# A change to a kernel

A Trainium2 kernel in Tile for eight cores. Each change is traced through the code before it is run; then its result is given, and at the end why.

## The inputs

From the reference program:

~~~python
D_MODEL = 1024
BATCH = 1
SEQ = 256
DEPTH = 1
HEAD_DIM = 64
NSA_HEADS = 8
NSA_KV_GROUPS = 2
NSA_REP = NSA_HEADS // NSA_KV_GROUPS
CMP_BLOCK = 32
CMP_STRIDE = 16
CMP_HIDDEN = 128
SLC_BLOCK = 64
SLC_TOP = 16
NSA_WINDOW = 512
NSA_QBLOCK = 64
FORCE_SCORE = 1.0e4
DIL_CONFIGS = ((128, 1), (512, 4), (2048, 16))
DIL_GROUPS = 3
DIL_HEADS_PER_GROUP = 4
DIL_HEADS = DIL_GROUPS * DIL_HEADS_PER_GROUP
DIL_QBLOCK = 128
D_FF = 2816
CONV_WIDTH = 3
RMS_EPS = 1e-6
NEG_INF = -1e30
D_IN = (NSA_HEADS * HEAD_DIM + 6 * NSA_KV_GROUPS * HEAD_DIM + 3 * NSA_HEADS
        + 3 * DIL_HEADS * HEAD_DIM + 2 * D_MODEL)
kernel_name = "hybrid_nsa_dilated_gated_merge"
_drawn_inputs = setup_float32
def setup_float32(seed: int = 0) -> dict:
    key = jax.random.key(0)
    ks = jax.random.split(key, 20)
    f = jnp.float32
    dh = HEAD_DIM
    def nrm(k, shape, scale):
        return jax.random.normal(k, shape, f) * scale
    return {
        "x": jax.random.normal(ks[0], (BATCH, SEQ, D_MODEL), f),
        "g_mix": 1.0 + nrm(ks[1], (DEPTH, D_MODEL), 0.01),
        "w_in": nrm(ks[2], (DEPTH, D_MODEL, D_IN), D_MODEL ** -0.5),
        "pe_cmp_k": nrm(ks[3], (DEPTH, CMP_BLOCK, dh), 0.1),
        "w_cmp_k1": nrm(ks[4], (DEPTH, CMP_BLOCK * dh, CMP_HIDDEN), (CMP_BLOCK * dh) ** -0.5),
        "w_cmp_k2": nrm(ks[5], (DEPTH, CMP_HIDDEN, dh), CMP_HIDDEN ** -0.5),
        "pe_cmp_v": nrm(ks[6], (DEPTH, CMP_BLOCK, dh), 0.1),
        "w_cmp_v1": nrm(ks[7], (DEPTH, CMP_BLOCK * dh, CMP_HIDDEN), (CMP_BLOCK * dh) ** -0.5),
        "w_cmp_v2": nrm(ks[8], (DEPTH, CMP_HIDDEN, dh), CMP_HIDDEN ** -0.5),
        "w_proj_nsa": nrm(ks[9], (DEPTH, NSA_HEADS * dh, D_MODEL), (NSA_HEADS * dh) ** -0.5),
        "w_proj_dil": nrm(ks[10], (DEPTH, DIL_HEADS_PER_GROUP * dh, D_MODEL), (DIL_HEADS_PER_GROUP * dh) ** -0.5),
        "w_out": nrm(ks[11], (DEPTH, D_MODEL, D_MODEL), D_MODEL ** -0.5),
        "g_ffn": 1.0 + nrm(ks[12], (DEPTH, D_MODEL), 0.01),
        "w_up": nrm(ks[13], (DEPTH, D_MODEL, 2 * D_FF), D_MODEL ** -0.5),
        "conv_w": nrm(ks[14], (DEPTH, CONV_WIDTH, D_FF), CONV_WIDTH ** -0.5),
        "conv_b": nrm(ks[15], (DEPTH, D_FF), 0.01),
        "w_down": nrm(ks[16], (DEPTH, D_FF, D_MODEL), D_FF ** -0.5),
        "g_final": 1.0 + nrm(ks[17], (D_MODEL,), 0.01),
    }
def setup_float32(seed=0):
    import zlib
    import numpy as np
    out = dict(_drawn_inputs(seed))
    spreads = {}
    factors = {'g_mix': 8.0,
     'pe_cmp_k': 8.0,
     'pe_cmp_v': 9.743,
     'g_ffn': 30.866,
     'conv_b': 41.613,
     'g_final': 33.064}
    for name, (base, spread) in spreads.items():
        noise = np.random.default_rng([zlib.crc32(name.encode()), seed]).standard_normal(out[name].shape)
        drawn = base * np.exp(spread * noise) if base else spread * noise
        out[name] = __import__('jax').numpy.asarray(drawn.astype(out[name].dtype))
    for name, factor in factors.items():
        out[name] = (out[name] * factor).astype(out[name].dtype)
    return out
def setup_inputs():
    return {k: jnp.asarray(v).astype(jnp.bfloat16) for k, v in setup_float32(0).items()}
~~~

## The kernel

This version passes the check below.

~~~python
import ml_dtypes
import numpy as np
import concourse.bass as bass
from concourse import mybir
BF = mybir.dt.bfloat16
FH = mybir.dt.float16
F32 = mybir.dt.float32
ACTF = mybir.ActivationFunctionType
ALU = mybir.AluOpType
AX = mybir.AxisListType
GROUPS = [list(range(8))]
BIG = 1.0e30
EPS = 1e-6
DIL = ((128, 1), (512, 4), (2048, 16))
DBASE = 1304
def input_shard_spec():
    ax = ("core_a", "core_b", "hbm")
    return {
        "w_cmp_k1": (None, ax[1:], None),
        "w_cmp_v1": (None, ax[1:], None),
        "pe_cmp_k": (None, ax[1:], None),
        "pe_cmp_v": (None, ax[1:], None),
        "w_proj_nsa": (None, None, ax),
        "w_proj_dil": (None, None, ax),
        "w_out": (None, None, ax),
        "g_ffn": (None, ax),
        "w_down": (None, None, ax),
        "g_final": (ax,),
    }
def _tables():
    q = np.arange(128)[:, None]
    k = np.arange(256)[None, :]
    d = 128 + q - k
    mc = np.where(d >= 0, d, BIG)
    md = np.zeros((2, 128, 3, 256))
    for s in range(2):
        d = 128 * s + q - k
        for g, (w, r) in enumerate(DIL):
            md[s, :, g] = np.where((d >= 0) & (d % r == 0) & (d <= w), d, BIG)
    mcmp = np.full((128, 2, 32), BIG)
    cval = np.zeros((128, 4))
    for i in range(2):
        for t in range(2):
            dd = 128 * t + q - (16 * np.arange(15)[None, :] + 31)
            mcmp[:, t, :15] = np.where(dd >= 0, dd, BIG)
            cval[:, 2 * i + t] = np.where(128 * t + q[:, 0] >= 31, 0.25, 0.0)
    tab = np.zeros((8, 128, 20), np.float32)
    dil_sl = (2.0 ** (-8.0 * np.arange(1, 13) / 12)).astype(np.float32).reshape(3, 4)
    for c in range(8):
        p = c // 2
        for i in range(2):
            tab[c, :, i] = -(2.0 ** -(2 * p + i + 1))
        for g in range(3):
            tab[c, :, 2 + g] = -dil_sl[g, p]
        tab[c, :, 8:12] = cval
        for j in range(4):
            tab[c, 32 * j:32 * j + 32, 13 + 2 * (j % 2) + j // 2] = 0.5
        tab[c, :, 12] = 0.125 if c < 3 else 1.0
    b = ml_dtypes.bfloat16
    return mc.astype(b), md.astype(b), mcmp.astype(b), tab
def kernel(tc, ins, outs):
    nc = tc.nc
    V, A, T, G, S = nc.vector, nc.scalar, nc.tensor, nc.gpsimd, nc.sync
    out = outs[0]
    mc_np, md_np, mcmp_np, tab_np = _tables()
    mc_d = nc.inline_tensor(mc_np, name="t_mc")
    md_d = nc.inline_tensor(md_np, name="t_md")
    mcmp_d = nc.inline_tensor(mcmp_np, name="t_mcmp")
    tab_d = nc.inline_tensor(tab_np, name="t_tab")
    idh_d = nc.inline_tensor(np.eye(128).astype(np.float16), name="t_idh")
    pid = S.partition_id()
    pp = pid // 2
    ss = pid % 2
    gg = pid // 4
    pid_pe = T.partition_id()
    ss_pe = pid_pe % 2
    pid_g = G.partition_id()
    ss_g = pid_g % 2
    pid_v = V.partition_id()
    gg_v = pid_v // 4
    ss_v = pid_v % 2
    coff_v = (pid_v % 4) * 8
    with tc.sbuf_pool(name="sb", bufs=1) as sb, tc.psum_pool(name="ps", bufs=1) as psp:
        def st(name, shape, dt=BF):
            return sb.tile(shape, dt, name=name)
        def ps(shape, dt=F32, tag="ps", bufs=5):
            return psp.tile(shape, dt, name=tag, tag=tag, bufs=bufs)
        def ld(name, shape, src, dt=BF, eng=S):
            t = st(name, shape, dt)
            eng.dma_start(out=t[:], in_=src)
            return t
        xin = ins["x"][0].rearrange("(t p) d -> p t d", p=128)
        win = ins["w_in"][0].rearrange("(p k) c -> p k c", p=128)
        x_sb = st("x_sb", [128, 2, 1024])
        S.dma_start(out=x_sb[:, 0, :], in_=xin[:, 0, :])
        A.dma_start(out=x_sb[:, 1, :], in_=xin[:, 1, :])
        eps = st("eps", [128, 1], F32)
        V.memset(eps[:], EPS)
        dmy = st("dmy", [128, 8], F32)
        A.activation(dmy[:, 0:1], eps[:], ACTF.Sqrt)
        idh = ld("idh", [128, 128], idh_d[:, :], FH, A)
        gmix_b = ld("gmix_b", [128, 8], ins["g_mix"][0].rearrange("(p k) -> p k", p=128), BF, A)
        wcb = st("wcb", [128, 8, 2, 64])
        S.dma_start(out=wcb[:, :, 0, :], in_=win[:, :, bass.ds(512 + gg * 64, 64)])
        S.dma_start(out=wcb[:, :, 1, :], in_=win[:, :, bass.ds(640 + gg * 64, 64)])
        tab = ld("tab", [128, 20], tab_d[bass.ds(pid, 1), :, :].rearrange("o p c -> (o p) c"), F32)
        wblk = st("wblk", [128, 8, 256])
        for h in range(2):
            S.dma_start(out=wblk[:, 4 * h:4 * h + 4, :], in_=win[:, 4 * h:4 * h + 4, bass.ds(DBASE + pid * 256, 256)])
        pe_b = st("pe_b", [8, 128])
        for kv, n in enumerate("kv"):
            S.dma_start(out=pe_b[:, 64 * kv:64 * kv + 64], in_=ins[f"pe_cmp_{n}"][0])
        w1 = st("w1", [128, 8, 128])
        for kv, n in enumerate("kv"):
            S.dma_start(out=w1[64 * kv:64 * kv + 64, :, :], in_=ins[f"w_cmp_{n}1"][0].rearrange("(l d) c -> d l c", d=64))
        wk = ld("wk", [128, 8, 64], win[:, :, bass.ds(768 + ss * 256 + gg * 64, 64)])
        wq = st("wq", [128, 8, 128])
        for h in range(2):
            S.dma_start(out=wq[:, 4 * h:4 * h + 4, :], in_=win[:, 4 * h:4 * h + 4, bass.ds(pp * 128, 128)])
        mc = ld("mc", [128, 256], mc_d[:, :])
        md = st("md", [128, 3, 256])
        S.dma_start(out=md[:], in_=md_d[bass.ds(ss, 1), :, :, :].rearrange("o p g k -> (o p) g k"))
        w2 = {n: ld("w2" + n, [128, 64], ins[f"w_cmp_{n}2"][0]) for n in "kv"}
        mcmp = ld("mcmp", [128, 2, 32], mcmp_d[:, :, :])
        def after(dma, what):
            tc.add_manual_dep(dma.ins, what.ins.name, mybir.DependencyInfo(mybir.DependencyClass.Sync, mybir.DependencyReason.DATA),
                              reason="late load")
        wvg = st("wvg", [128, 8, 134])
        wm = st("wm", [128, 8, 2, 128])
        cwr = st("cwr", [4, 352])
        wupA = [[st(f"wupA{h}{j}", [128, 4, 256]) for j in range(2)] for h in range(2)]
        wupB = [st(f"wupB{j}", [128, 8, 96]) for j in range(2)]
        wupi = ins["w_up"][0].rearrange("(k p) c -> p k c", p=128)
        def load_a2(h, j, i):
            k = 4 * h + 2 * i
            return S.dma_start(out=wupA[h][j][:, 2 * i:2 * i + 2, :], in_=wupi[:, k:k + 2, bass.ds(2816 * j + pid * 256, 256)])
        def load_a(h, j):
            return S.dma_start(out=wupA[h][j][:], in_=wupi[:, 4 * h:4 * h + 4, bass.ds(2816 * j + pid * 256, 256)])
        def load_b(j):
            return S.dma_start(out=wupB[j][:], in_=wupi[:, :, bass.ds(2816 * j + 2048 + pid * 96, 96)])
        wo = st("wo", [128, 8, 128])
        wo_src = ins["w_out"][0].rearrange("(p k) c -> p k c", p=128)
        def loads_mid(what):
            late = []
            def lda(t, src):
                late.append(S.dma_start(out=t, in_=src))
            lda(wvg[:, :, 128:134], win[:, :, bass.ds(1280 + pp * 6, 6)])
            lda(wvg[:, :, 0:64], win[:, :, bass.ds(896 + ss * 256 + gg * 64, 64)])
            lda(wvg[:, :, 64:128], win[:, :, bass.ds(DBASE + 2048 + pp * 64, 64)])
            for j in (1, 0):
                for h in range(2):
                    lda(wm[:, 4 * h:4 * h + 4, j, :], win[:, 4 * h:4 * h + 4, bass.ds(3608 + 1024 * j + pid * 128, 128)])
            wdl = st("wdl", [64, 4, 128])
            wna = st("wna", [128, 4, 128])
            gffn_b = st("gffn_b", [128, 1])
            lda(gffn_b[:], ins["g_ffn"][0].rearrange("(p o) -> p o", o=1))
            lda(wdl[:], ins["w_proj_dil"][0].rearrange("(k p) c -> p k c", p=64))
            lda(wna[:], ins["w_proj_nsa"][0].rearrange("(k p) c -> p k c", p=128))
            for h in range(2):
                lda(wo[:, 4 * h:4 * h + 4, :], wo_src[:, 4 * h:4 * h + 4, :])
            late.append(load_a(0, 0))
            for c, o in ((slice(0, 256), bass.ds(pid * 256, 256)), (slice(256, 352), bass.ds(2048 + pid * 96, 96))):
                lda(cwr[0:3, c], ins["conv_w"][0][:, o])
                lda(cwr[3:4, c], ins["conv_b"][:, o])
            for d in late:
                after(d, what)
            return wdl, wna, gffn_b
        GC = st("GC", [128, 8, 30], F32)
        GD = st("GD", [64, 8, 256], FH)
        G1b = st("G1b", [64, 8, 128])
        G1 = [st(f"G1_{t}", [128, 8, 128]) for t in range(2)]
        G2 = [st(f"G2_{q}", [128, 8, 64]) for q in range(4)]
        G3 = [st(f"G3_{t}", [128, 8, 128]) for t in range(2)]
        GS = st("GS", [128, 8, 2], F32)
        G4 = [st(f"G4_{i}", [128, 8, 256]) for i in range(2)] + [st(f"G4_{2 + t}", [128, 6, 128]) for t in range(2)]
        GF = [st(f"GF_{t}", [128, 8, 1], F32) for t in range(2)]
        G5 = [st(f"G5_{t}", [128, 8, 128]) for t in range(2)]
        every = [GC, GD, G1b, *G1, *G2, *G3, GS, *G4, *GF, *G5]
        with tc.collective(replica_groups=GROUPS, shared_outs=[e[:] for e in every], sems=len(every) + 2) as cc:
            sems = iter(cc.sems)
            def gather(dst, payload):
                sem = next(sems)
                cc.remote_dma_broadcast_einops(dst, payload, remote_sem=sem, repeat="R p f -> S p R f")
                cc.wait_inc(sem, 16, acquire=[dst])
            def gather_rows(dst, payload, k):
                sem = next(sems)
                cc.remote_dma_broadcast_einops(dst[:], payload, remote_sem=sem, repeat="R (a k) f -> S (R a) k f", sizes={"k": k})
                cc.wait_inc(sem, 16, acquire=[dst[:]])
            def a2a(dst, payload):
                sem = next(sems)
                cc.remote_dma_broadcast_einops(dst[:], payload, remote_sem=sem, rearrange="R P S F -> S P R F")
                cc.wait_inc(sem, 16, acquire=[dst[:]])
            def warm(n, src, w=256, tag="ps"):
                j = ps([128, 256], tag=tag, bufs=5 if tag == "ps" else 1)
                for _ in range(n):
                    T.matmul(j[:, 0:w], src[:, 0:128], src[:, 0:w], start=True, stop=True)
            E = mybir.EngineType
            ms = tc.manual_schedule(engines={E.PE, E.Activation, E.DVE, E.Pool})
            ms.__enter__()
            wrm = st("wrm", [128, 256])
            V.memset(wrm[:], 0.0)
            cl = st("cl", [128, 2])
            V.tensor_copy(cl[:, 0:1], wrm[:, bass.ds(coff_v, 1)])
            V.tensor_copy(cl[:, 1:2], wrm[:, bass.ds(gg_v, 1)])
            V.tensor_copy(cl[:, 0:1], wrm[:, bass.ds(ss_v, 1)])
            jd = ps([128, 64])
            T.matmul(jd[:], wrm[:, 0:128], wrm[:, bass.ds(ss_pe * 128, 64)], start=True, stop=True)
            gl = st("gl", [128, 1])
            G.tensor_copy(gl[:], wrm[:, bass.ds(ss_g, 1)])
            warm(13, wrm)
            nhalf = st("nhalf", [128, 2], F32)
            G.memset(nhalf[:], -0.5)
            gmix = st("gmix", [128, 8], F32)
            Vn = [st(f"Vn{t}", [128, 2, 192], FH) for t in range(2)]
            Vd = st("Vd", [128, 2, 2, 64], FH)
            hdk = st("hdk", [128, 32])
            hdv = st("hdv", [128, 4, 32])
            hdvf = st("hdvf", [128, 15], F32)
            ones = st("ones", [128, 128])
            onesh = st("onesh", [128, 128], FH)
            dg = st("dg", [128, 5, 128], FH)
            usb = st("usb", [128, 3, 258])
            z8 = st("z8", [128, 8], F32)
            junk_a = st("junk_a", [128, 2, 512])
            junk_v = st("junk_v", [128, 2, 512])
            sqa = st("sqa", [128, 2], F32)
            sqv = st("sqv", [128, 2], F32)
            sq = st("sq", [128, 2], F32)
            rs1 = st("rs1", [128, 2], F32)
            Drs = st("Drs", [128, 2, 128], FH)
            rs0 = st("rs0", [128, 2], F32)
            for t in range(2):
                a, b = 512, 1024
                A.activation(junk_a[:, t, 0:a], x_sb[:, t, 0:a], ACTF.Square, scale=1.0 / 32, accum_out=sqa[:, t:t + 1])
                V.scalar_tensor_tensor(junk_v[:, t, 0:b - a], x_sb[:, t, a:b], 1.0 / 1024, x_sb[:, t, a:b], ALU.mult, ALU.mult,
                                       accum_out=sqv[:, t:t + 1])
                if t == 1:
                    V.reciprocal(rs1[:, 0:1], rs0[:, 0:1])
                    V.tensor_scalar(Drs[:, 0, :], idh[:], rs1[:, 0:1], None, ALU.mult)
                V.scalar_tensor_tensor(sq[:, t:t + 1], sqv[:, t:t + 1], EPS, sqa[:, t:t + 1], ALU.add, ALU.add)
                A.activation(rs0[:, t:t + 1], sq[:, t:t + 1], ACTF.Sqrt)
            V.tensor_copy(gmix[:], gmix_b[:])
            V.reciprocal(rs1[:, 1:2], rs0[:, 1:2])
            V.tensor_scalar(Drs[:, 1, :], idh[:], rs1[:, 1:2], None, ALU.mult)
            hT = [st(f"hT{t}", [128, 8, 128], FH) for t in range(2)]
            for t in range(2):
                if t == 0:
                    pt = [ps([128, 5, 128], tag="sd", bufs=1), ps([128, 3, 128])]
                    dv = [(0, 5, pt[0])]
                else:
                    pt = [ps([128, 4, 128]), ps([128, 3, 128]), ps([128, 1, 128], tag="acc", bufs=1)]
                    dv = [(0, 4, pt[0]), (4, 5, pt[2])]
                nv = dv[-1][1]
                pk_ = [p_[:, k - a, :] for a, b, p_ in dv for k in range(a, b)] + [pt[1][:, k - nv, :] for k in range(nv, 8)]
                for k in (5, 0, 1, 6, 2, 3, 7, 4):
                    T.matmul(pk_[k], x_sb[:, t, k::8], Drs[:, t, :], start=True, stop=True, skip_group_check=True)
                for a, b, src in dv:
                    V.tensor_tensor(hT[t][:, a:b, :], src[:], gmix[:, a:b].rearrange("p (k o) -> p k o", o=1).to_broadcast([128, b - a, 128]), ALU.mult)
                for k in range(nv, 8):
                    A.activation(hT[t][:, k, :], pt[1][:, k - nv, :], ACTF.Copy, scale=gmix[:, k:k + 1])
            A.activation(dmy[:, 1:2], hT[1][:, 7, 0:1], ACTF.Exp, scale=0.0)
            for i in range(5):
                G.tensor_scalar(dg[:, i, :], idh[:], tab[:, i:i + 1], None, ALU.mult)
            G.memset(hdk[:], 0.0)
            G.memset(hdv[:], 0.0)
            G.memset(z8[:], 0.0)
            G.memset(usb[:, :, 0:2], 0.0)
            def proj(out_ap, w_of_k):
                for t in range(2):
                    for k in range(8):
                        T.matmul(out_ap[:, t * 128:(t + 1) * 128], w_of_k(k), hT[t][:, k, :], start=(t == 0 and k == 0),
                                 stop=(t == 1 and k == 7), skip_group_check=True)
            def projh(out_ap, w_of_k, t):
                for k in range(8):
                    T.matmul(out_ap, w_of_k(k), hT[t][:, k, :], start=(k == 0), stop=(k == 7))
            X = st("X", [128, 8, 15], FH)
            pc = ps([128, 272])
            proj(pc[:, 0:256], lambda k: wcb[:, k, :, :])
            payc = st("payc", [128, 30], F32)
            payd = st("payd", [64, 2, 2, 2, 256], FH)
            def hidden():
                for kv in range(2):
                    r = slice(64 * kv, 64 * kv + 64)
                    ph = ps([128, 15])
                    for l in range(8):
                        T.matmul(ph[:], w1[r, l, :], X[r, l, :], start=(l == 0), stop=(l == 7))
                    A.activation(payc[:, 15 * kv:15 * kv + 15], ph[:], ACTF.Copy)
                gather(GC[:], payc[:])
            def blk_mm(j):
                pb = [ps([128, 128]) for t in range(2)]
                for t in range(2):
                    projh(pb[t][:], lambda k: wblk[:, k, j * 128:(j + 1) * 128], t)
                return pb
            def blk_out(j, pb):
                last = None
                for hh in range(2):
                    r = slice(64 * hh, 64 * hh + 64)
                    s0, s1 = (pb[t][r, :].rearrange("p (o f) -> p o f", o=1).to_broadcast([64, 2, 128]) for t in range(2))
                    A.activation(payd[:, j, hh, :, 0:128], s0, ACTF.Copy, scale=tab[r, 12:13])
                    last = V.tensor_scalar(payd[:, j, hh, :, 128:256], s1, tab[r, 12:13], None, ALU.mult)
                return last
            pb = [ps([128, 128]) for t in range(2)]
            projh(pb[0][:], lambda k: wblk[:, k, 0:128], 0)
            pe_ps = ps([128, 8])
            T.matmul(pe_ps[:], pe_b[:], idh[0:8, 0:8], start=True, stop=True)
            pe = st("pe", [128, 8], F32)
            V.tensor_copy(pe[:], pe_ps[:])
            V.tensor_tensor(X[:], pc[:, bass.ds(coff_v, 240)].rearrange("p (b l) -> p l b", l=16)[:, 0:8, :],
                            pe[:].rearrange("p (l o) -> p l o", o=1).to_broadcast([128, 8, 15]), ALU.add)
            projh(pb[1][:], lambda k: wblk[:, k, 0:128], 1)
            blk_out(0, pb)
            pb = blk_mm(1)
            gate = blk_out(1, pb)
            hidden()
            a2a(GD, payd[:].rearrange("p a b c f -> p (a b c) f"))
            wdl, wna, gffn_b = loads_mid(gate)
            for t in range(2):
                G.memset(Vn[t][:, 0, :], 0.0)
            G.memset(ones[:], 1.0 / 1024)
            G.memset(onesh[:], 1.0)
            sps = [None, None]
            def bias(t):
                n = 128 * (t + 1)
                sps[t] = ps([128, 2, n])
                for i in range(2):
                    T.matmul(sps[t][:, i, :], dg[:, i, :], mc[:, 256 - n:256], start=(i == 0), stop=False, skip_group_check=True)
            D = [st(f"D{t}", [128, 2, 128], FH) for t in range(2)]
            Q = [st(f"Q{t}", [64, 2, 128], FH) for t in range(2)]
            kT = [st(f"kT{t}", [64, 128], FH) for t in range(2)]
            nm = [st(f"nm{t}", [128, 2], F32) for t in range(2)]
            P = [st(f"P{t}", [128, 2, 128 * (t + 1)], FH) for t in range(2)]
            l = [st(f"l{t}", [128, 2], F32) for t in range(2)]
            r = [st(f"r{t}", [128, 2], F32) for t in range(2)]
            def k_proj(t):
                pk = ps([64, 128])
                projh(pk[:], lambda k: wk[:, k, :], t)
                A.activation(kT[t][:], pk[:], ACTF.Copy)
            def q_mm(t):
                pq = ps([128, 128])
                projh(pq[:], lambda k: wq[:, k, :], t)
                return pq
            def q_out(t, pq):
                for i in range(2):
                    A.activation(Q[t][:, i, :], pq[64 * i:64 * i + 64, :], ACTF.Copy, scale=0.125)
            def score(t):
                for i in range(2):
                    for b in range(t + 1):
                        T.matmul(sps[t][:, i, b * 128:(b + 1) * 128], Q[t][:, i, :], kT[b][:], start=False, stop=(b == t), skip_group_check=True)
            def pexp(t, i):
                A.activation(P[t][:, i, :], sps[t][:, i, :], ACTF.Exp, bias=nm[t][:, i:i + 1], accum_out=l[t][:, i:i + 1])
            k_proj(0)
            pq = q_mm(0)
            bias(0)
            q_out(0, pq)
            z = st("z", [128, 2, 15], F32)
            z2 = st("z2", [128, 2, 15], F32)
            V.tensor_reduce(z[:], GC[:, bass.ds(gg_v * 4, 4), :].rearrange("p r (a b) -> p a b r", a=2), AX.X, ALU.add)
            k_proj(1)
            score(0)
            V.tensor_tensor(z2[:], z[:], z[:], ALU.mult)
            V.tensor_scalar(z2[:], z2[:], 0.044715, 1.0, ALU.mult, ALU.add)
            V.tensor_reduce(nm[0][:], sps[0][:], AX.X, ALU.max, negate=True)
            V.tensor_tensor(z2[:], z2[:], z[:], ALU.mult)
            sd = ps([128, 3, 256], tag="sd", bufs=1)
            for g in range(3):
                T.matmul(sd[:, g, :], dg[:, 2 + g, :], md[:, g, :], start=(g != 1), stop=False, skip_group_check=True)
            for g in range(3):
                T.matmul(sd[:, g, :], GD[:, g, bass.ds(ss_pe * 128, 128)], GD[:, 3 + g, :], start=False, stop=True, skip_group_check=True)
            pexp(0, 0)
            A.activation(z2[:], z2[:], ACTF.Tanh, scale=0.7978845608028654)
            pexp(0, 1)
            nmd = st("nmd", [128, 1], F32)
            V.tensor_reduce(nmd[:], sd[:], AX.XY, ALU.max, negate=True)
            V.scalar_tensor_tensor(hdk[:, 0:15], z2[:, 0, :], 1.0, z[:, 0, :], ALU.add, ALU.mult)
            G.tensor_tensor(hdvf[:], z2[:, 1, :], z[:, 1, :], ALU.mult)
            G.tensor_tensor(hdvf[:], hdvf[:], z[:, 1, :], ALU.add)
            G.tensor_copy(hdv[:, :, 0:15], hdvf[:].rearrange("p (o f) -> p o f", o=1).to_broadcast([128, 4, 15]))
            pq = q_mm(1)
            bias(1)
            q_out(1, pq)
            pvt = ps([128, 2, 2, 64], FH)
            for b in range(2):
                for g in range(2):
                    T.transpose(pvt[:, b, g, :], GD[:, 6 + g, b * 128:(b + 1) * 128], idh[0:64, 0:64])
            sc = ps([128, 4, 32])
            for j in range(4):
                T.matmul(sc[:, j, :], dg[:, j // 2, :], mcmp[:, j % 2, :], start=(j == 0), stop=False, skip_group_check=True)
            score(1)
            V.tensor_reduce(nm[1][:], sps[1][:], AX.X, ALU.max, negate=True)
            Pd = st("Pd", [128, 3, 256], FH)
            ld_ = st("ld_", [128, 1], F32)
            A.activation(Pd[:], sd[:], ACTF.Exp, bias=nmd[:], accum_out=ld_[:])
            A.activation(Vd[:], pvt[:], ACTF.Copy)
            pkv = ps([128, 96])
            pkc = pkv[0:64, 0:32]
            pvc = pkv[:, 32:96]
            T.matmul(pkc, w2["k"][:], hdk[:], start=True, stop=True, skip_group_check=True)
            T.matmul(pvc, hdv[:].rearrange("p a b -> p (a b)"), w2["v"][:], start=True, stop=True, skip_group_check=True)
            kcT = st("kcT", [64, 32], FH)
            V.tensor_scalar(kcT[:], pkc, 0.5, None, ALU.mult)
            V.reciprocal(ld_[:], ld_[:])
            V.reciprocal(r[0][:], l[0][:])
            Dd = st("Dd", [128, 128], FH)
            V.tensor_scalar(Dd[:], idh[:], ld_[:], None, ALU.mult)
            pvs = []
            def pv_mm(t, ks=range(8)):
                if len(pvs) == t:
                    pvs.append(ps([128, 134]))
                for k in ks:
                    T.matmul(pvs[t][:], hT[t][:, k, :], wvg[:, k, :], start=(k == 0), stop=(k == 7))
            def pv_out(t):
                A.activation(Vn[t][:, :, 64:128], pvs[t][:, 0:128].rearrange("p (a b) -> p a b", a=2), ACTF.Copy)
            pv_mm(0)
            pv_mm(1, range(4))
            for j in range(4):
                T.matmul(sc[:, j, :], Q[j % 2][:, j // 2, :], kcT[:], start=False, stop=True, skip_group_check=True)
            pv_mm(1, range(4, 8))
            mcx = st("mcx", [128, 4], F32)
            sc_s = st("sc_s", [128, 4, 32], F32)
            sc_e = st("sc_e", [128, 4, 32], F32)
            V.tensor_reduce(mcx[:], sc[:], AX.X, ALU.max)
            tg = [st(f"tg{t}", [128, 6], F32) for t in range(2)]
            gw = [st(f"gw{t}", [128, 2], F32) for t in range(2)]
            gcm = st("gcm", [128, 2, 2], F32)
            pexp(1, 0)
            A.activation(tg[0][:], pvs[0][:, 128:134], ACTF.Tanh, scale=0.5)
            pexp(1, 1)
            A.activation(tg[1][:], pvs[1][:, 128:134], ACTF.Tanh, scale=0.5)
            V.tensor_tensor(sc_s[:], sc[:], mcx[:].rearrange("p (a o) -> p a o", o=1).to_broadcast([128, 4, 32]), ALU.subtract)
            vc_s = st("vc_s", [128, 64])
            A.activation(vc_s[:], pvc, ACTF.Copy)
            A.activation(sc_e[:], sc_s[:], ACTF.Exp)
            PT = [st(f"PT{t}", [128, 2, 128 * (t + 1)], FH) for t in range(2)]
            def gate_w(t, eng, off):
                eng.tensor_scalar(gw[t][:], tg[t][:, bass.ds(1 + off, 4)][:, 0:4:3], 1.0, 0.5, ALU.add, ALU.mult)
            def gate_c(t):
                V.scalar_tensor_tensor(gcm[:, :, t], tg[t][:, 0:6:3], 1.0, tab[:, 8 + t:12:2], ALU.add, ALU.mult)
            def nsa_d(t, i, eng):
                eng.tensor_scalar(D[t][:, i, :], idh[:], r[t][:, i:i + 1], gw[t][:, i:i + 1], ALU.mult, ALU.mult)
            gate_w(0, G, ss_g)
            nsa_d(0, 0, G)
            nsa_d(0, 1, G)
            gate_c(0)
            V.reciprocal(r[1][:], l[1][:])
            gate_w(1, V, ss_v)
            gate_c(1)
            VC = st("VC", [128, 2, 2, 64])
            G.tensor_tensor(VC[:], vc_s[:].rearrange("p (a b c) -> p a b c", a=1, b=1).to_broadcast([128, 2, 2, 64]),
                            tab[:, 13:17].rearrange("p (a b c) -> p a b c", a=2, b=2).to_broadcast([128, 2, 2, 64]), ALU.mult)
            pps = {}
            def nsa_p(t):
                pps[t] = ps([128, 2 * (t + 1), 128])
                for i in range(2):
                    for b in range(t + 1):
                        T.matmul(pps[t][:, i * (t + 1) + b, :], P[t][:, i, b * 128:(b + 1) * 128], D[t][:, i, :],
                                 start=True, stop=True, skip_group_check=True)
            def nsa_pv(t):
                for i in range(2):
                    for b in range(t + 1):
                        T.matmul(O_ps[t][:], Vn[b][:, 0, 64 - 64 * i:192 - 64 * i],
                                 PT[t][:, i, b * 128:(b + 1) * 128], start=(i == 0 and b == 0), stop=False, skip_group_check=True)
            sg = st("sg", [128, 2, 256], F32)
            pzs = {}
            def merge_mm(j, ts=(0, 1), ks=range(8)):
                if j not in pzs:
                    pzs[j] = ps([128, 256])
                for t in ts:
                    for k in ks:
                        T.matmul(pzs[j][:, t * 128:(t + 1) * 128], wm[:, k, j, :], hT[t][:, k, :], start=(t == 0 and k == 0),
                                 stop=(t == 1 and k == 7), skip_group_check=True)
                return pzs[j]
            def merge_act(j, pz):
                A.activation(sg[:, j, :], pz[:], ACTF.Tanh, scale=0.5)
                G.tensor_scalar(sg[:, j, :], sg[:, j, :], 1.0, 0.5, ALU.add, ALU.mult)
            ppd = [ps([128, 256], tag="sd", bufs=1), None, ps([128, 256], tag="acc", bufs=1)]
            for g in (0, 2, 1):
                if g == 1:
                    ppd[1] = ps([128, 256])
                for b in range(2):
                    T.matmul(ppd[g][:, b * 128:(b + 1) * 128], Pd[:, g, b * 128:(b + 1) * 128], Dd[:], start=True, stop=True,
                             skip_group_check=True)
            PTd = [st(f"PTd{g}", [128, 2, 128], FH) for g in range(3)]
            lc = st("lc", [128, 4], F32)
            Pc = st("Pc", [128, 4, 32], FH)
            nsa_d(1, 0, V)
            V.tensor_reduce(lc[:], sc_e[:], AX.X, ALU.add)
            nsa_d(1, 1, V)
            V.reciprocal(lc[:], lc[:])
            pv_out(0)
            A.activation(PTd[2][:].rearrange("p a b -> p (a b)"), ppd[2][:], ACTF.Copy)
            merge_mm(1, (0,))
            A.activation(PTd[1][:].rearrange("p a b -> p (a b)"), ppd[1][:], ACTF.Copy)
            V.tensor_copy(PTd[0][:].rearrange("p a b -> p (a b)"), ppd[0][:])
            V.tensor_tensor(lc[:], lc[:], gcm[:].rearrange("p a b -> p (a b)"), ALU.mult)
            V.tensor_tensor(Pc[:], sc_e[:], lc[:].rearrange("p (a o) -> p a o", o=1).to_broadcast([128, 4, 32]), ALU.mult)
            nsa_p(0)
            nsa_p(1)
            pv_out(1)
            A.activation(PT[0][:], pps[0][:], ACTF.Copy)
            A.activation(PT[1][:].rearrange("p i (b q) -> p (i b) q", b=2), pps[1][:], ACTF.Copy)
            Od = ps([64, 128])
            for n, g in enumerate((1, 0, 2)):
                for b in range(2):
                    T.matmul(Od[:], Vd[:, b, g, :] if g < 2 else Vn[b][:, 1, 64:128], PTd[g][:, b, :], start=(n == 0 and b == 0), stop=(n == 2 and b == 1))
            pay1b = st("pay1b", [64, 128])
            A.activation(pay1b[:], Od[:], ACTF.Copy)
            gather(G1b[:], pay1b[:])
            O_ps = [ps([128, 128], tag="acc", bufs=1), ps([128, 128])]
            nsa_pv(0)
            ptc = ps([128, 128], FH)
            T.transpose(ptc[:], Pc[:].rearrange("p a b -> p (a b)"), idh[:])
            PTc = st("PTc", [128, 128], FH)
            V.tensor_copy(PTc[:], ptc[:])
            nsa_pv(1)
            merge_mm(1, (1,), range(3))
            for t in range(2):
                T.matmul(O_ps[t][:], VC[:, t, :, :], PTc[:], start=False, stop=True, skip_group_check=True)
            pay1 = [st(f"pay1_{t}", [128, 128]) for t in range(2)]
            V.tensor_copy(pay1[0][:], O_ps[0][:])
            gather(G1[0][:], pay1[0][:])
            gate = A.activation(pay1[1][:], O_ps[1][:], ACTF.Copy)
            gather(G1[1][:], pay1[1][:])
            pz1 = merge_mm(1, (1,), range(3, 8))
            merge_act(1, pz1)
            pz0 = merge_mm(0)
            merge_act(0, pz0)
            A.activation(dmy[:, 2:3], sg[:, 0, 0:1], ACTF.Gelu_apprx_tanh)
            after(load_a(1, 0), gate)
            after(load_a2(0, 1, 0), gate)
            gffn = st("gffn", [128, 1], F32)
            G.tensor_copy(gffn[:], gffn_b[:])
            mb = st("mb", [128, 256], F32)
            ma = st("ma", [128, 256], F32)
            mixed = [st(f"mixed{q}", [128, 64]) for q in range(4)]
            for t in range(2):
                h = slice(t * 128, t * 128 + 128)
                yb = ps([128, 128])
                for R in range(4):
                    T.matmul(yb[:], wdl[:, R, :], G1b[:, 2 * R + t, :], start=(R == 0), stop=(R == 3))
                V.tensor_tensor(mb[:, h], yb[:], sg[:, 1, h], ALU.mult)
                ya = ps([128, 128])
                for R in range(8):
                    T.matmul(ya[:], wna[:, R // 2, :], G1[t][:, R, :], start=(R == 0), stop=(R == 7))
                for q in range(2):
                    c = slice(t * 128 + 64 * q, t * 128 + 64 * q + 64)
                    V.tensor_tensor(ma[:, c], ya[:, 64 * q:64 * q + 64], sg[:, 0, c], ALU.mult)
                for q in (2 * t, 2 * t + 1):
                    gate2 = V.tensor_tensor(mixed[q][:], ma[:, 64 * q:64 * q + 64], mb[:, 64 * q:64 * q + 64], ALU.add)
                    gather_rows(G2[q], mixed[q][:], 8)
            after(load_a2(0, 1, 1), gate2)
            pcw = ps([128, 3, 4])
            for i in range(3):
                src = cwr[:, 0:256].rearrange("q (c two) -> q two c", two=2)[:, i, :] if i < 2 else cwr[:, 256:352]
                T.matmul(pcw[0:(128, 128, 96)[i], i, :], src, idh[0:4, 0:4], start=True, stop=True, skip_group_check=True)
            cw = st("cw", [128, 3, 4], F32)
            V.tensor_copy(cw[:, 0:2, :], pcw[:, 0:2, :])
            V.tensor_copy(cw[0:96, 2, :], pcw[0:96, 2, :])
            cdg = st("cdg", [128, 9, 128])
            def conv_diag(js):
                for j in js:
                    np_ = 128 if j < 6 else 96
                    V.tensor_scalar(cdg[0:np_, j, :], idh[0:np_, :], cw[0:np_, j // 3, j % 3:j % 3 + 1], None, ALU.mult)
            conv_diag(range(4))
            x1p = [ps([128, 64]), ps([128, 64]), ps([128, 64]), ps([128, 64], tag="sd", bufs=1)]
            pidc = bass.ds(pid_pe * 128, 128)
            for q in range(4):
                T.matmul(x1p[q][:], x_sb[:, q // 2, pidc], idh[:, 64 * (q % 2):64 * (q % 2) + 64], start=True, stop=False, skip_group_check=True)
            warm(4, wna[:, 0, :], 128)
            pay3 = [st(f"pay3{q}", [128, 64]) for q in range(4)]
            sq1 = st("sq1", [128, 256])
            x1T = st("x1T", [128, 256])
            psq = ps([128, 2])
            pays = st("pays", [128, 2], F32)
            for q in range(4):
                for R in range(8):
                    T.matmul(x1p[q][:], wo[:, R, :], G2[q][:, R, :], start=False, stop=(R == 7), skip_group_check=True)
                gate3 = A.activation(pay3[q][:], x1p[q][:], ACTF.Copy, scale=gffn[:])
                c = slice(64 * (q % 2), 64 * (q % 2) + 64)
                gather(G3[q // 2][:, :, c], pay3[q][:])
                A.activation(sq1[:, 64 * q:64 * q + 64], x1p[q][:], ACTF.Square)
                V.tensor_copy(x1T[:, 64 * q:64 * q + 64], x1p[q][:])
            warm(9, wna[:, 0, :], 128)
            for t in range(2):
                T.matmul(psq[:, t:t + 1], sq1[:, t * 128:(t + 1) * 128], ones[:, 0:1], start=True, stop=True)
            gate = V.tensor_scalar(pays[:], psq[:], EPS / 8, None, ALU.add)
            gather(GS[:], pays[:])
            conv_diag(range(4, 9))
            y = [ps([128, 128], tag="acc", bufs=1), ps([128, 128], tag="sd", bufs=1)]
            for t in range(2):
                T.matmul(y[t][:], x1T[:, t * 128:(t + 1) * 128], idh[:], start=True, stop=False, skip_group_check=True)
            wdn = st("wdn", [128, 8, 2, 128])
            wdn2 = st("wdn2", [128, 6, 128])
            wdni = ins["w_down"][0]
            after(load_a(1, 1), gate3)
            for j in range(2):
                after(load_b(j), gate)
            for h in range(2):
                after(S.dma_start(out=wdn[:, 4 * h:4 * h + 4, :, :],
                                  in_=wdni[1024 * h:1024 * h + 1024, :].rearrange("(r p i) c -> p r i c", p=128, i=2)), gate)
            after(S.dma_start(out=wdn2[:], in_=wdni[2048:2816, :].rearrange("(p k) c -> p k c", k=6)), gate)
            gf = st("gf", [128, 128])
            after(S.dma_start(out=gf[:], in_=ins["g_final"].rearrange("(o c) -> o c", o=1).to_broadcast([128, 128])), gate)
            s2 = st("s2", [128, 2], F32)
            s2i = st("s2i", [128, 2], F32)
            V.tensor_reduce(s2[:], GS[:].rearrange("p r t -> p t r"), AX.X, ALU.add)
            G.tensor_tensor(s2i[:], s2[:], nhalf[:], ALU.pow)
            D2 = st("D2", [128, 2, 128], FH)
            for t in range(2):
                V.tensor_scalar(D2[:, t, :], idh[:], s2i[:, t:t + 1], None, ALU.mult)
            rb_ps = ps([128, 256])
            Rb = st("Rb", [128, 256], F32)
            def wsl(i, k, j):
                if i < 2:
                    return wupA[k // 4][j][:, k % 4, :].rearrange("p (c two) -> p two c", two=2)[:, i, :]
                return wupB[j][:, k, :]
            M = (128, 128, 96)
            up, gp, cp = {}, {}, {}
            def mm3(o, i, j, ts=(0, 1), own=False, ks=range(8)):
                for t in ts:
                    for k in ks:
                        T.matmul(o[:M[i], t * 128:(t + 1) * 128], wsl(i, k, j), G3[t][:, k, :],
                                 start=((own or t == 0) and k == 0), stop=((own or t == 1) and k == 7), skip_group_check=True)
            def do_u(i):
                V.tensor_tensor(usb[:M[i], i, 2:258], up[i][:M[i], :], Rb[:M[i], :], ALU.mult)
            def do_conv(i):
                cp[i] = ps([128, 256])
                m = M[i]
                for j in range(3):
                    T.matmul(cp[i][:m, :], cdg[:m, 3 * i + j, :m], usb[:m, i, j:j + 256], start=(j == 0), stop=(j == 2))
            ge = [st(f"ge{i}", [128, 256], F32) for i in range(3)]
            gr = [st(f"gr{i}", [128, 256], F32) for i in range(3)]
            act = [st(f"act{i}", [128, 256]) for i in range(3)]
            def do_gr(i, h=slice(0, 256)):
                V.tensor_tensor(gr[i][:M[i], h], gp[i][:M[i], h], Rb[:M[i], h], ALU.mult)
            def do_act(i, h=slice(0, 256)):
                m = M[i]
                A.activation(ge[i][:m, h], cp[i][:m, h], ACTF.Gelu_apprx_tanh, bias=cw[:m, i, 3:4])
                V.tensor_tensor(act[i][:m, h], gr[i][:m, h], ge[i][:m, h], ALU.mult)
            def act_v(i):
                do_gr(i)
                do_act(i)
                gather(G4[i][:], act[i][:])
            up[0] = ps([128, 256])
            up[1] = ps([128, 256])
            for t in range(2):
                mm3(up[0], 0, 0, (t,))
                mm3(up[1], 1, 0, (t,))
            for t in range(2):
                T.matmul(rb_ps[:, t * 128:(t + 1) * 128], onesh[:], D2[:, t, :], start=True, stop=True)
            A.activation(Rb[:], rb_ps[:], ACTF.Copy)
            do_u(0)
            do_u(1)
            gp[0] = ps([128, 256])
            mm3(gp[0], 0, 1)
            do_conv(0)
            act_v(0)
            gp[1] = ps([128, 256])
            mm3(gp[1], 1, 1)
            do_conv(1)
            act_v(1)
            up[2] = ps([128, 256])
            mm3(up[2], 2, 0)
            do_u(2)
            gpt = [ps([128, 256]) for t in range(2)]
            for t in range(2):
                h = slice(t * 128, t * 128 + 128)
                if t == 0:
                    mm3(gpt[0], 2, 1, (0,), own=True)
                    mm3(gpt[1], 2, 1, (1,), own=True, ks=range(2))
                    do_conv(2)
                else:
                    mm3(gpt[1], 2, 1, (1,), own=True, ks=range(2, 8))
                gp[2] = gpt[t]
                if t == 0:
                    do_gr(2, h)
                    do_act(2, h)
                    h1 = slice(128, 256)
                    A.activation(ge[2][:96, h1], cp[2][:96, h1], ACTF.Gelu_apprx_tanh, bias=cw[:96, 2, 3:4])
                    V.tensor_tensor(gr[2][:96, h1], ge[2][:96, h1], Rb[:96, h1], ALU.mult)
                else:
                    V.tensor_tensor(act[2][:96, h], gp[2][:96, h], gr[2][:96, h], ALU.mult)
                gather_rows(G4[2 + t], act[2][:96, h], 6)
            A.activation(dmy[0:96, 4:5], ge[2][0:96, 255:256], ACTF.Sqrt, scale=0.0, bias=eps[0:96, :])
            def ymm(t, i, R):
                if i < 2:
                    return (t, G4[i][:, R, t * 128:(t + 1) * 128], wdn[:, R, i, :])
                return (t, G4[2 + t][:, R, :], wdn2[:, R, :])
            mm = [ymm(0, 0, R) for R in range(8)] + [ymm(1, 0, R) for R in range(8)] + [ymm(0, 1, R) for R in range(8)]
            mm += [ymm(1, 1, R) for R in range(2)] + [ymm(0, 2, R) for R in range(6)]
            mm += [ymm(1, 1, R) for R in range(2, 8)] + [ymm(1, 2, R) for R in range(6)]
            last = {t: max(n for n, m in enumerate(mm) if m[0] == t) for t in range(2)}
            for n, (t, a, b) in enumerate(mm):
                T.matmul(y[t][:], a, b, start=False, stop=(n == last[t]), skip_group_check=True)
            pf = st("pf", [128, 2], F32)
            j5 = st("j5", [128, 2, 128])
            pay5 = st("pay5", [128, 2, 128])
            fin = st("fin", [128, 2, 1024])
            sf = st("sf", [128, 4], F32)
            sr = st("sr", [128, 2], F32)
            j8 = st("j8", [128, 2, 8], F32)
            for t in range(2):
                A.activation(j5[:, t, :], y[t][:], ACTF.Square, scale=1.0 / 32, accum_out=pf[:, t:t + 1])
                V.tensor_tensor(pay5[:, t, :], y[t][:], gf[:], ALU.mult)
                gather(GF[t][:], pf[:, t:t + 1])
                gather(G5[t][:], pay5[:, t, :])
            def fnorm(t):
                V.scalar_tensor_tensor(j8[:, t, :], GF[t][:, :, 0], EPS / 8, z8[:], ALU.add, ALU.add, accum_out=sf[:, 2 * t:2 * t + 1])
                A.activation(sf[:, 2 * t + 1:2 * t + 2], sf[:, 2 * t:2 * t + 1], ACTF.Sqrt)
            def fout(t, h):
                c = slice(512 * h, 512 * h + 512)
                V.tensor_scalar(fin[:, t, c].rearrange("p (r c) -> p r c", r=4), G5[t][:, 4 * h:4 * h + 4, :], sr[:, t:t + 1], None, ALU.mult)
                (S, A)[h].dma_start(out=out[0, t * 128:(t + 1) * 128, c], in_=fin[:, t, c])
            fnorm(0)
            V.reciprocal(sr[:, 0:1], sf[:, 1:2])
            fout(0, 0)
            fnorm(1)
            fout(0, 1)
            V.reciprocal(sr[:, 1:2], sf[:, 3:4])
            fout(1, 0)
            fout(1, 1)
            ms.__exit__(None, None, None)
~~~

## The check

Each version is built for the chip and then run in the instruction-level simulator with its race detector on. The run must end, and the outputs must be finite and agree with the reference within bounds. A version can fail by a data race, a semaphore race, a deadlock, NaN or inf, wrong values, a read of memory that it has not written, or a refusal by the build. The simulator fills memory that was never written with NaN and refuses most reads of bytes that still belong to an earlier tile. Tile gives a tile its slot at its first write; tiles of one tag take their slots in the order in which the code first writes them, while other ready work may be reordered; a deadlock over slots is found when the kernel is built. The race detector takes semaphore waits and drains, with what follows from them, as order. Queue order serves between TensorE's matmuls and transposes, except in the row-tile case below; on another engine it does not order a compute instruction's write after an earlier compute instruction's read, whatever the distance. It also counts as data races, when nothing orders them, two engines on one PSUM bank and 32-partition quadrant, reads included; two matmuls from different row tiles of one tiling mode into one bank and quadrant; and two Pool instructions in which different Q7 cores both read or both write the same 16 partitions, the cores being counted from each operand's start partition. A wait on an engine's compute instruction covers its earlier compute instructions. Most reads of SBUF or PSUM bytes last written under another tensor's name are refused, padding included.

## Change 1, to the kernel above

~~~diff
--- before.py
+++ after.py
@@ -129,17 +129,22 @@
         wm = st("wm", [128, 8, 2, 128])
         cwr = st("cwr", [4, 352])
         wupA = [[st(f"wupA{h}{j}", [128, 4, 256]) for j in range(2)] for h in range(2)]
-        wupB = [st(f"wupB{j}", [128, 8, 96]) for j in range(2)]
+        wupB = [st("wupB0", [128, 8, 96]), st("wupB1", [128, 4, 96])]
+        wupC = st("wupC", [128, 4, 352])
         wupi = ins["w_up"][0].rearrange("(k p) c -> p k c", p=128)
         def load_a2(h, j, i):
             k = 4 * h + 2 * i
-            return S.dma_start(out=wupA[h][j][:, 2 * i:2 * i + 2, :], in_=wupi[:, k:k + 2, bass.ds(2816 * j + pid * 256, 256)])
+            return S.dma_start(out=wupA[h][j][:, 2 * i:2 * i + 2, :], in_=wupi[:, k:k + 2, bass.ds(2816 * j + pid * 352, 256)])
         def load_a(h, j):
-            return S.dma_start(out=wupA[h][j][:], in_=wupi[:, 4 * h:4 * h + 4, bass.ds(2816 * j + pid * 256, 256)])
+            return S.dma_start(out=wupA[h][j][:], in_=wupi[:, 4 * h:4 * h + 4, bass.ds(2816 * j + pid * 352, 256)])
         def load_b(j):
-            return S.dma_start(out=wupB[j][:], in_=wupi[:, :, bass.ds(2816 * j + 2048 + pid * 96, 96)])
+            n = 8 - 4 * j
+            return S.dma_start(out=wupB[j][:], in_=wupi[:, 0:n, bass.ds(2816 * j + pid * 352 + 256, 96)])
+        def load_c():
+            return S.dma_start(out=wupC[:], in_=wupi[:, 4:8, bass.ds(2816 + pid * 352, 352)])
         wo = st("wo", [128, 8, 128])
         wo_src = ins["w_out"][0].rearrange("(p k) c -> p k c", p=128)
+        gf = st("gf", [128, 128])
         def loads_mid(what):
             late = []
             def lda(t, src):
@@ -159,9 +164,9 @@
             for h in range(2):
                 lda(wo[:, 4 * h:4 * h + 4, :], wo_src[:, 4 * h:4 * h + 4, :])
             late.append(load_a(0, 0))
-            for c, o in ((slice(0, 256), bass.ds(pid * 256, 256)), (slice(256, 352), bass.ds(2048 + pid * 96, 96))):
-                lda(cwr[0:3, c], ins["conv_w"][0][:, o])
-                lda(cwr[3:4, c], ins["conv_b"][:, o])
+            lda(cwr[0:3, :], ins["conv_w"][0][:, bass.ds(pid * 352, 352)])
+            lda(cwr[3:4, :], ins["conv_b"][:, bass.ds(pid * 352, 352)])
+            lda(gf[:], ins["g_final"].rearrange("(o c) -> o c", o=1).to_broadcast([128, 128]))
             for d in late:
                 after(d, what)
             return wdl, wna, gffn_b
@@ -591,15 +596,14 @@
             wdn = st("wdn", [128, 8, 2, 128])
             wdn2 = st("wdn2", [128, 6, 128])
             wdni = ins["w_down"][0]
-            after(load_a(1, 1), gate3)
+            after(load_c(), gate3)
             for j in range(2):
                 after(load_b(j), gate)
             for h in range(2):
                 after(S.dma_start(out=wdn[:, 4 * h:4 * h + 4, :, :],
-                                  in_=wdni[1024 * h:1024 * h + 1024, :].rearrange("(r p i) c -> p r i c", p=128, i=2)), gate)
-            after(S.dma_start(out=wdn2[:], in_=wdni[2048:2816, :].rearrange("(p k) c -> p k c", k=6)), gate)
-            gf = st("gf", [128, 128])
-            after(S.dma_start(out=gf[:], in_=ins["g_final"].rearrange("(o c) -> o c", o=1).to_broadcast([128, 128])), gate)
+                                  in_=wdni[1408 * h:1408 * h + 1408, :].rearrange("(r q) c -> r q c", r=4)[:, 0:256, :].rearrange("r (p i) c -> p r i c", i=2)), gate)
+            after(S.dma_start(out=wdn2[:].rearrange("(r a) k c -> r a k c", r=8),
+                              in_=wdni.rearrange("(r q) c -> r q c", r=8)[:, 256:352, :].rearrange("r (a k) c -> r a k c", k=6)), gate)
             s2 = st("s2", [128, 2], F32)
             s2i = st("s2i", [128, 2], F32)
             V.tensor_reduce(s2[:], GS[:].rearrange("p r t -> p t r"), AX.X, ALU.add)
@@ -610,6 +614,8 @@
             rb_ps = ps([128, 256])
             Rb = st("Rb", [128, 256], F32)
             def wsl(i, k, j):
+                if j == 1 and k >= 4:
+                    return wupC[:, k - 4, 256:352] if i == 2 else wupC[:, k - 4, 0:256].rearrange("p (c two) -> p two c", two=2)[:, i, :]
                 if i < 2:
                     return wupA[k // 4][j][:, k % 4, :].rearrange("p (c two) -> p two c", two=2)[:, i, :]
                 return wupB[j][:, k, :]
~~~

### Trace

1. Hunks in order.
 - Hunk 1: `wupB` becomes [128,8,96] and [128,4,96]. `wupC` [128,4,352] is new. `load_a2`, `load_a` and `load_b` move to column base `pid * 352`. `load_c` is new. `gf` is created earlier.
 - Hunk 2: the four `cwr` loads become two contiguous ones, and the `gf` load joins the `late` list.
 - Hunk 3: `load_a(1, 1)` becomes `load_c()`. The sources of `wdn` and `wdn2` are re-indexed, and the destination of `wdn2` is rearranged with its partition axis split. The old `gf` lines go.
 - Hunk 4: `wsl` reads `wupC` for j == 1, k >= 4.
 - No PSUM tag, bank or remote semaphore changes.

2. Channel ownership. Before, core c held channels 256c..256c+255 and 2048+96c..+95. Now it holds 352c..352c+351, with the first 256 as blocks i = 0, 1 (channel 352c + 2p + i) and the last 96 as block 2. Eight times 352 is 2816, so `D_FF` is covered once. Every consumer must agree: w_up, conv_w, conv_b and w_down.

3. Bounds for w_up (5632 columns). `2816 * j + pid * 352 + 256` with j = 1, pid = 7 is 2816 + 2464 + 256 = 5536, plus 96 is 5632, exactly the end. `load_c` at pid 7 starts at 5280 and ends at 5632. `load_a` at j = 1, pid 7 would end at 5536. All lie inside.

4. Are all weight bytes written before being read?
 - j = 0: `load_a(0, 0)` fills k 0..3 and `load_a(1, 0)` fills k 4..7. `load_b(0)` has n = 8 and fills all eight k.
 - j = 1, k 0..3: `load_a2(0, 1, 0)` writes k 0,1 and `load_a2(0, 1, 1)` writes k 2,3. `load_b(1)` has n = 4 and fills `wupB1` fully.
 - j = 1, k 4..7: `load_c` writes `wupC`, and `wsl` sends every such read there with index k-4 = 0..3.
 - `wupA[1][1]` now has no write and no read. A tile gets its slot at its first write, so it takes none and nothing reads it.

5. Operands of `wsl`. At i = 1, k = 4, j = 1, `wupC[:, 0, 0:256]` split as (c two) gives elements 1, 3, ..., 255: 128 columns at step 2, the form `wupA` already has. At i = 2, `256:352` gives 96 columns, equal to M[2]. At k = 7 the index is 3, in range. Partition start is 0 and the dtype stays bf16, so the TensorE operands are ordinary.

6. Conv parameters. `cwr[0:3, :]` takes [3,352] from `conv_w` at 352c, and `cwr[3:4, :]` takes [1,352]. The transposing matmuls use `cwr[:, 0:256]` as (c two) and `cwr[:, 256:352]`, giving channels 352c + 2p + i and 352c + 256 + p. These match step 2. All four rows and all 352 columns are written.

7. `gf`. It is created before `loads_mid` is called, the load writes all 128x128, and the only read is `V.tensor_tensor(pay5[:, t, :], y[t][:], gf[:], ...)`, much later. The name is unique in a bufs=1 pool, so it shares no slot. Its manual dependency is on `gate = blk_out(1, pb)`, a Vector instruction that needs none of the late loads, so no cycle arises. Tile tracks the DMA write against the Vector read. This closes.

8. `load_c` and `gate3`. `gate3` is the last ACT copy of `x1p`, q = 3. Its inputs are `G2`, `wo`, `x_sb`, `idh` and `gffn`, none dependent on `load_c`. The first reader is `mm3(gp[0], 0, 1)`, after it. Is anything queued on S ahead of it that needs it? The preceding S loads wait on earlier gates, so the order has no loop.

9. Space. `wupB1` falls from 1536 to 768 bytes per partition and `wupC` adds 2816: 2816 - 768 = 2048. So growth is 2 KiB; the total is not worth forming.

10. `wdn`. For h = 1 the source rows are 1408..2815, split r = 4 by q = 352. Rows 0..255 of each are taken, then (p i). Thus `wdn[p, 4+r, i]` = row 352(4+r) + 2p + i. `G4[i][:, R, :]` holds, at partition p, channel 352R + 2p + i. For R = 0 and R = 7 both agree. The shape is [128,4,2,128] on each side, and i with c is one 256-element run on both.

11. `wdn2` values. `gather_rows(G4[2 + t], ..., 6)` puts row 6a + k of core R at partition 16R + a, slot k. The new source puts row 352r + 256 + 6a + k at [r, a, k], and the destination view "(r a) k c" names partition 16r + a. At r = 7, a = 15, k = 5 the row is 2464 + 256 + 95 = 2815, the last. Shapes are [8,16,6,128] on both sides. The mapping as written is right.

12. Is the `wdn2` destination a legal DMA pattern? The tensor row has 768 elements, so the view's steps are r: 12288, a: 768, k: 128, c: 1. Dim `a` is non-leading and steps one whole partition. The Trainium skill's DMA page warns that such an SBUF-side pattern builds but mis-addresses, the DGE taking partitions from dim 0 only. Carried literally, the transfer would start on partitions 0, 16, ..., 112 and run 16 * 1536 = 24576 bytes along each, leaving the other partitions unwritten; `ymm(t, 2, R)` would then read unwritten weights.

13. Does the view have to be carried literally? 16 * 768 = 12288, so r and a fold exactly into one dim of 128 partitions at step 768, and k with c folds to 768 contiguous elements: the plain whole tile. This differs from the page's `(k p) f -> p k f`, whose reordered partition axes cannot fold. The source folds to 8 runs of 12288, with equal count and order; the page notes DMAs whose two sides' dims are split differently. Whether the builder folds each side, or cuts the destination again to match the source's 8, is not in the printed lines. The element order is correct under a flat reading too. This remains the one open risk.

14. Late-load fences. `wdn2` is still one DMA under `after(..., gate)`, with the whole tile as destination, so the matmuls' dependency on it is recorded. No wait was removed apart from those tied to the removed DMAs.

15. Forecast. All index sets agree, every read has a writer under its own name, and no ordering loop appears. The riskiest access is the destination `wdn2[:].rearrange("(r a) k c -> r a k c", r=8)`; exact folding of r and a into the 128 partitions closes it if the builder folds. If it does not, unwritten partitions of `wdn2` would be met first. A pass is the likelier result.

Verdict before the run: it passes the check (chance of passing: 66 in 100).

### Result

The version read memory that it had not written, or went out of bounds.

~~~text
concourse.bass_interp.WorkerFailure: Worker process crashed during simulation: 1 (exit code 1), 2 (exit code 1), 3 (exit code 1), 4 (exit code 1), 5 (exit code 1), 6 (exit code 1), 7 (exit code 1), 8 (exit code 1)
Worker 1 raised ValueError: wdn2_842: access pattern [[12288, 8], [1, 12288]] at element offset 0, with 2-byte elements, spans bytes [0, 24576) of each partition, counted from the tensor's first byte there, but the tensor's bytes there are [0, 1536). On trn2 a run past the end does not wrap into the next partition: it lands on whatever is allocated after the tensor in the same one. Keep the access inside the tensor, or allocate one tensor that covers the whole range
(The other workers' errors are in this exception's `raised`, and on stderr.)
~~~

## Trying a fix

Step 12 found it. The message's `[[12288, 8], [1, 12288]]` on `wdn2_842` is the split view: eight starts, 12288 elements or 24576 bytes along each, against a 1536-byte row. The folding hoped for in step 13 does not happen.

~~~diff
--- before.py
+++ after.py
@@ -603,6 +603,7 @@
                 after(S.dma_start(out=wdn[:, 4 * h:4 * h + 4, :, :],
                                   in_=wdni[1408 * h:1408 * h + 1408, :].rearrange("(r q) c -> r q c", r=4)[:, 0:256, :].rearrange("r (p i) c -> p r i c", i=2)), gate)
-            after(S.dma_start(out=wdn2[:].rearrange("(r a) k c -> r a k c", r=8),
-                              in_=wdni.rearrange("(r q) c -> r q c", r=8)[:, 256:352, :].rearrange("r (a k) c -> r a k c", k=6)), gate)
+            for R in range(8):
+                after(S.dma_start(out=wdn2[16 * R:16 * R + 16, :, :],
+                                  in_=wdni[352 * R + 256:352 * R + 352, :].rearrange("(a k) c -> a k c", k=6)), gate)
             s2 = st("s2", [128, 2], F32)
             s2i = st("s2i", [128, 2], F32)
~~~

Each DMA now has 16 partitions as dim 0 and 768 elements in each row, so none runs past 1536 bytes. Row 352R + 256 + 6a + k lands at partition 16R + a, slot k, as `gather_rows` places the activations; the eight pieces fill all 128 partitions. The new risk is seven more fenced DMAs whose completions the `wdn2` matmuls must await, or a fault in the other re-indexed loads that this one hid. Both look small. Chance of passing: 86 in 100.

The patched version passed the check.

The run confirms that eight loads of 16 partitions each stay inside `wdn2` and that all the re-indexed weights give values within bounds; the patched version was not run on a chip. It cures the fault: each DMA steps its partitions through dim 0, and every load keeps the change's rows and its gate. It gives up the single DMA for `wdn2`. No other printed load splits a partition axis of its destination.

## Why change 1 failed

The deciding rule is on the Trainium skill's DMA page: an SBUF-side pattern takes its partitions from dim 0 only, and later steps run on inside that partition's row. Before the change the destination was the plain `wdn2[:]`, with all 128 partitions in dim 0 and one row's 768 elements behind each, which protected the load.

On a chip the load would go wrong too: the same page records such patterns, measured on trn2, building, running and landing in unrelated SBUF bytes. This kernel on a chip is not run.

The trace in hindsight. Step 12 found the fault, quoted the rule and worked out the run's length. Step 13 then argued it away. It noted that r and a fold into 128 partitions at step 768, and leaned on that, although no printed line folds a partition split back. It named a destination cut to match the source's 8 runs as possible, but gave that too little weight. Its contrast with `(k p) f -> p k f` does not help: the page's wording covers any non-leading dim that steps whole partitions, and `a` is one.

Step 15 was also off in naming unwritten partitions of `wdn2` as what "would be met first": the check stops at the DMA's own out-of-range access, before any matmul could read them. The row mappings of steps 10 and 11 hold, and the patched version keeps both.

To carry over. When a change splits the partition axis of an SBUF tile in a DMA's access pattern, keep every partition step in dim 0 or issue one DMA per block; do not count on the split being folded back, even where the strides would allow it.
